# A change to a kernel

A Trainium2 kernel in Tile. Each change is traced through the code before it is run; then its result is given, and at the end why.

## The inputs

From the reference program:

~~~python
D_MODEL = 2048
BATCH = 1
SEQ = 256
DEPTH = 2
ATT_HEAD_DIM = 64
ATT_SLOTS = 8
DILATION_PAIRS = ((128, 1), (512, 4), (2048, 16))
N_DIL = len(DILATION_PAIRS)
ATT_HEADS = ATT_SLOTS * N_DIL
ATT_WIDTH = ATT_HEADS * ATT_HEAD_DIM
ATT_OUT = ATT_SLOTS * ATT_HEAD_DIM
SSD_HEAD_DIM = 64
SSD_INNER = D_MODEL // 2
SSD_HEADS = SSD_INNER // SSD_HEAD_DIM
SSD_GROUPS = 2
SSD_HPG = SSD_HEADS // SSD_GROUPS
SSD_STATE = 128
SSD_CONV = 5
SSD_CHUNK = 128
CONV_CH = SSD_INNER + 2 * SSD_GROUPS * SSD_STATE
POOL_WINDOWS = (2, 4, 8, 16)
POOL_GROUP = D_MODEL // 16
POOL_WIDTH = POOL_GROUP * len(POOL_WINDOWS)
MIX_WIDTH = ATT_OUT + SSD_INNER + POOL_WIDTH
IN_SIZES = (ATT_WIDTH, ATT_WIDTH, ATT_WIDTH, SSD_INNER, CONV_CH, 2 * SSD_HEADS, POOL_WIDTH)
IN_WIDTH = sum(IN_SIZES)
D_FF = -(-8 * D_MODEL // (3 * 256)) * 256
RMS_EPS = 1e-6
NEG_INF = -1e30
kernel_name = "hybrid_dilated_ssd_pool_encoder"
_drawn_inputs = setup_inputs
def setup_inputs(seed: int = 0) -> dict:
    key = jax.random.key(seed)
    ks = jax.random.split(key, 20)
    f32 = jnp.float32
    nrm = lambda k, shape, scale: jax.random.normal(k, shape, f32) * scale
    dt0 = jnp.exp(jax.random.uniform(ks[6], (DEPTH, 2, SSD_HEADS), f32) * (math.log(0.1) - math.log(0.001))
                  + math.log(0.001))
    return {
        "x": nrm(ks[0], (BATCH, SEQ, D_MODEL), 1.0),
        "norm1_w": 1.0 + nrm(ks[1], (DEPTH, D_MODEL), 0.02),
        "w_in": nrm(ks[2], (DEPTH, D_MODEL, IN_WIDTH), D_MODEL ** -0.5),
        "conv_w": nrm(ks[3], (DEPTH, SSD_CONV, CONV_CH), SSD_CONV ** -0.5),
        "conv_b": nrm(ks[4], (DEPTH, CONV_CH), 0.02),
        "dt_bias": dt0 + jnp.log(-jnp.expm1(-dt0)),
        "a_log": jnp.log(jax.random.uniform(ks[7], (DEPTH, 2, SSD_HEADS), f32, 1.0, 16.0)),
        "d_skip": 1.0 + nrm(ks[8], (DEPTH, SSD_HEADS), 0.02),
        "ssd_norm_w": 1.0 + nrm(ks[9], (DEPTH, SSD_INNER), 0.02),
        "pool_w": nrm(ks[10], (DEPTH, len(POOL_WINDOWS), POOL_GROUP, POOL_GROUP), POOL_GROUP ** -0.5),
        "pool_scale": 1.0 + nrm(ks[11], (DEPTH, POOL_WIDTH), 0.02),
        "w_out": nrm(ks[12], (DEPTH, MIX_WIDTH, D_MODEL), MIX_WIDTH ** -0.5),
        "norm2_w": 1.0 + nrm(ks[13], (DEPTH, D_MODEL), 0.02),
        "w_gate": nrm(ks[14], (DEPTH, D_MODEL, D_FF), D_MODEL ** -0.5),
        "w_up": nrm(ks[15], (DEPTH, D_MODEL, D_FF), D_MODEL ** -0.5),
        "w_down": nrm(ks[16], (DEPTH, D_FF, D_MODEL), D_FF ** -0.5),
        "final_norm_w": 1.0 + nrm(ks[17], (D_MODEL,), 0.02),
    }
def setup_inputs(seed=0):
    import zlib
    import numpy as np
    out = dict(_drawn_inputs(seed))
    spreads = {}
    factors = {'d_skip': 6.145,
     'ssd_norm_w': 3.456,
     'pool_scale': 5.417,
     'norm2_w': 3.356,
     'final_norm_w': 2.826}
    for name, (base, spread) in spreads.items():
        noise = np.random.default_rng([zlib.crc32(name.encode()), seed]).standard_normal(out[name].shape)
        drawn = base * np.exp(spread * noise) if base else spread * noise
        out[name] = __import__('jax').numpy.asarray(drawn.astype(out[name].dtype))
    for name, factor in factors.items():
        out[name] = (out[name] * factor).astype(out[name].dtype)
    return out
~~~

## The kernel

This version passes the check below.

~~~python
from contextlib import ExitStack
import numpy as np
import concourse.bass as bass
import concourse.tile as tile
from concourse import mybir
F32 = mybir.dt.float32
F32R = mybir.dt.float32r
AF = mybir.ActivationFunctionType
ALU = mybir.AluOpType
L = 2
T = 256
KT = 16
D = 2048
DFF = 5632
PARTS = (4, 4, 3)
ATT = 1536
INNER = 1024
EPS = 1e-6
SLOT_D = [2.0 ** (-(s + 1) / 3.0) for s in range(8)]
GROUP_C = [2.0 ** (-8.0 * g / 3.0) for g in range(3)]
P_N1, P_N2, P_CW, P_CB, P_SN, P_PS, P_DT, P_NUM = 0, 16, 32, 92, 104, 112, 116, 118
C_U, C_ONE, C_LW, C_ID, C_QS, C_NUM = 0, 128, 256, 384, 512, 516
LEAD = 3
RAW_AHEAD = 2
HELD = 2
HEADS_AT = 6
CONV_ORDER = (8, 9, 10, 11, 0, 1, 2, 3, 4, 5, 6, 7)
MIX_ATT = (8, 9, 10, 14)
MIX_POOL = (15, 13, 12, 11)
def trunk(ctx, tc, xT, xin, wall, par, fin, dsk, plw, cst, dtab, rcnt, out):
    nc = tc.nc
    PE, ACT, DVE, POOL = nc.tensor, nc.scalar, nc.vector, nc.gpsimd
    const = ctx.enter_context(tc.tile_pool(name="const", bufs=1))
    xres = ctx.enter_context(tc.tile_pool(name="xres", bufs=2))
    rawp = ctx.enter_context(tc.tile_pool(name="rawp", bufs=3))
    hlp = ctx.enter_context(tc.tile_pool(name="hlp", bufs=LEAD + 2))
    s2 = ctx.enter_context(tc.tile_pool(name="s2", bufs=38))
    s1 = ctx.enter_context(tc.tile_pool(name="s1", bufs=10))
    pp = ctx.enter_context(tc.tile_pool(name="pp", bufs=4))
    ep = ctx.enter_context(tc.tile_pool(name="ep", bufs=8))
    sm = ctx.enter_context(tc.tile_pool(name="sm", bufs=2))
    accp = ctx.enter_context(tc.tile_pool(name="accp", bufs=4, space=bass.MemoryType.PSUM))
    auxp = ctx.enter_context(tc.tile_pool(name="auxp", bufs=4, space=bass.MemoryType.PSUM))
    drp = ctx.enter_context(tc.tile_pool(name="drp", bufs=2, space=bass.MemoryType.DRAM))
    ctx.enter_context(tc.manual_schedule())
    def t2(name, dt=F32):
        return s2.tile([128, 512], dt, tag="t2", name=name)
    def t1(name, dt=F32):
        return s1.tile([128, 256], dt, tag="t1", name=name)
    def t3(name, dt=F32):
        return ep.tile([128, 3, T], dt, tag="e", name=name)
    def bank(name):
        return auxp.tile([128, 512], F32, tag="aux", name=name)
    units = []
    off = 0
    def add(kind, l, j, n=KT, **kw):
        nonlocal off
        w = n * 128
        units.append(dict(kind=kind, l=l, j=j, n=n, w=w, src=wall[off:off + 128 * w].rearrange("(p w) -> p w", p=128), **kw))
        off += 128 * w
    def build_units():
        for l in range(L):
            for j in range(8):
                add("z", l, j, q=j % 4, nq=4)
            add("dt", l, 0)
            for j in CONV_ORDER:
                add("xbc", l, j)
            for j in range(12):
                add("v", l, j, q=j % 4, nq=4)
            for j in range(24):
                add("qk", l, j)
            for j in (3, 2, 1, 0):
                add("u", l, j)
            for n in range(HELD):
                for q in range(3):
                    add("out", l, n, q=q, nq=4)
            for n in range(HELD):
                add("out", l, n, q=3, nq=4)
            for n in range(HELD, 4):
                for q in range(4):
                    add("out", l, n, q=q, nq=4)
            f0 = 0
            for p, nf in enumerate(PARTS):
                for f in range(f0, f0 + nf):
                    for kind in ("gate", "up"):
                        for q in range(4):
                            add(kind, l, f, q=q, nq=4)
                for n in range(4):
                    for q in range(nf):
                        add("down", l, n, q=q, nq=nf, part=p, f0=f0)
                f0 += nf
    build_units()
    NU = len(units)
    raw = {}
    halves = {}
    def load(i):
        if i < NU:
            u = units[i]
            raw[i] = rawp.tile([128, 2048], F32, tag="raw", name="raw")[:, :u["w"]]
            if i == 0:
                for c in range(0, 2048, 512):
                    nc.sync.dma_start(raw[i][:, c:c + 512], u["src"][:, c:c + 512])
            else:
                nc.sync.dma_start(raw[i], u["src"])
    def prep(hx):
        i, h = divmod(hx, 2)
        if i >= NU:
            return
        n = units[i]["n"]
        s = slice(0, (n + 1) // 2 * 128) if h == 0 else slice((n + 1) // 2 * 128, n * 128)
        w = s.stop - s.start
        hi = hlp.tile([128, 1024], F32R, tag="hi", name="whi")[:, :w]
        lo = hlp.tile([128, 1024], F32R, tag="lo", name="wlo")[:, :w]
        q = 512 if i == 0 else 1024
        for c in range(0, w, q):
            e = min(c + q, w)
            r = raw[i][:, s.start + c:s.start + e]
            ACT.copy(hi[:, c:e], r)
            DVE.tensor_tensor(lo[:, c:e], r, hi[:, c:e].bitcast(F32), op=ALU.subtract)
        halves[hx] = (hi, lo)
    xs = [xres.tile([128, D], F32, tag="xs", name="xs") for _ in range(2)]
    xt = {}
    def x_load(k):
        for kk in range(k, k + 4, 2):
            t = t2("xt")
            nc.sync.dma_start(t.rearrange("p (a b) -> p a b", a=2), xT[:, kk:kk + 2])
            xt[kk], xt[kk + 1] = t[:, :T], t[:, T:]
    epst = const.tile([128, 1], F32, name="epst")
    DVE.memset(epst, EPS)
    warm = const.tile([128, 1], F32, name="warm")
    ACT.activation(warm, epst, AF.Square)
    pr = const.tile([128, L, P_NUM], F32, name="pr")
    nc.sync.dma_start(pr, par)
    for i in range(RAW_AHEAD):
        x_load(4 * i)
        load(i)
    cs = const.tile([128, C_NUM], F32, name="cs")
    ds = const.tile([128, L, 16], F32, name="ds")
    dtb = const.tile([128, 2, 512], F32, name="dtb")
    def const_load(n):
        if n == 0:
            nc.sync.dma_start(cs, cst)
        elif n == 12:
            for c in range(2):
                nc.sync.dma_start(xs[c], xin[c])
        elif n == 4:
            nc.gpsimd.dma_start(ds, dsk.partition_broadcast(128))
            nc.sync.dma_start(dtb, dtab)
    triU = cs[:, C_U:C_U + 128]
    triL = cs[:, C_LW:C_LW + 128]
    ones = cs[:, C_ONE:C_ONE + 128]
    ident = cs[:, C_ID:C_ID + 128]
    st = {}
    def xpair(k, l, off, v=None):
        if k == 0:
            st["xp"] = [None] * KT
        t = t2("xp", F32R)
        v = xt[k] if v is None else v
        w = pr[:, l, off + k:off + k + 1]
        ACT.activation(t[:, :T], v, AF.Copy, scale=w)
        DVE.scalar_tensor_tensor(t[:, T:], v, w, t[:, :T].bitcast(F32), op0=ALU.mult, op1=ALU.subtract)
        st["xp"][k] = t
    def residual(n, accs):
        for c in range(2):
            x = xs[c][:, n * 512:n * 512 + 512]
            DVE.tensor_tensor(x, x, accs[c], op=ALU.add)
    def squares(n):
        if n == 0:
            st["ssq"] = sm.tile([128, 8], F32, name="ssq", bufs=1)
        for c in range(2):
            q = t2("sq")
            ACT.activation(q, xs[c][:, n * 512:n * 512 + 512], AF.Square, accum_out=st["ssq"][:, c * 4 + n:c * 4 + n + 1])
    def xtrans_feat(n, l, off, half):
        p = bank("xf")
        for b in range(2):
            f = (4 * n + 2 * half + b) * 128
            for c in range(2):
                PE.transpose(p[:, b * T + c * 128:b * T + c * 128 + 128], xs[c][:, f:f + 128], ident)
                yield
        for b in range(2):
            xpair(4 * n + 2 * half + b, l, off, p[:, b * T:b * T + T])
    def rstd_cols():
        r = sm.tile([128, T + 4], F32, name="rbc", bufs=1)
        q = r[:, T:T + 2]
        DVE.tensor_reduce(q, st["ssq"].rearrange("p (c n) -> p c n", c=2), axis=mybir.AxisListType.X, op=ALU.add)
        ACT.activation(q, q, AF.Sqrt, scale=1.0 / D, bias=epst)
        DVE.reciprocal(q, q)
        st["r"] = r
    def rstd_rows():
        r = st["r"]
        p = bank("rr")
        for c in range(2):
            PE.matmul(p[:, c * 128:c * 128 + 128], lhsT=r[:, T + c:T + c + 1].to_broadcast([128, 128]), rhs=ident,
                      start=True, stop=True)
            yield
        ACT.copy(r[:, :T], p[:, :T])
    def rstd_parity():
        r = st["r"]
        p = bank("rp")
        for c in range(2):
            PE.matmul(p[:, c:c + 1], lhsT=r[:, c:T:2], rhs=ident[:, :1], start=True, stop=True)
            yield
        DVE.tensor_copy(r[:, T + 2:T + 4], p[:, :2])
    def sqacc(k):
        if k == 0:
            st["sa"] = t1("sa")
            ACT.activation(st["sa"], xt[0], AF.Square)
        else:
            q = t1("sq")
            ACT.activation(q, xt[k], AF.Square)
            (DVE if k == KT - 1 else POOL).tensor_tensor(st["sa"], st["sa"], q, op=ALU.add)
    def stats_pe():
        p = bank("ss")
        sa = st["sa"]
        PE.matmul(p[:, :T], lhsT=ones, rhs=sa, start=True, stop=True)
        for c in range(2):
            PE.matmul(p[:, T + c:T + c + 1], lhsT=sa[:, c * 128:(c + 1) * 128], rhs=ones[:, :1],
                      start=True, stop=True)
            PE.matmul(p[:, T + 2 + c:T + 3 + c], lhsT=sa[:, c::2], rhs=ones[:, :1], start=True, stop=True)
        r = sm.tile([128, T + 4], F32, name="rbc", bufs=1)
        ACT.activation(r, p[:, :T + 4], AF.Sqrt, scale=1.0 / D, bias=epst)
        DVE.reciprocal(r, r)
        st["r"] = r
    def comb(acc, name="cd"):
        c = t1("cc")
        ACT.copy(c, acc[:, T:])
        d = t1(name)
        DVE.tensor_tensor(d, acc[:, :T], c, op=ALU.add)
        return d
    def weights(i, k):
        nh = (units[i]["n"] + 1) // 2
        hi, lo = halves[2 * i + k // nh]
        c = slice((k % nh) * 128, (k % nh) * 128 + 128)
        return hi[:, c], lo[:, c]
    def mm_tile(acc, w, rhs, first, last):
        hi, lo = w
        if not last:
            PE.matmul(acc, lhsT=hi, rhs=rhs, start=first, stop=False)
            side_slot()
        PE.matmul(acc[:, T:], lhsT=lo, rhs=rhs[:, :T], start=False, stop=False)
        side_slot()
        if last:
            PE.matmul(acc, lhsT=hi, rhs=rhs, start=False, stop=True)
    def mm_feature(i, operand, n, mid):
        acc = accp.tile([128, 512], F32, tag="acc", name="acc")
        for k in range(n):
            mid(k)
            mm_tile(acc, weights(i, k), operand(k), k == 0, k == n - 1)
        del halves[2 * i], halves[2 * i + 1]
        return acc
    def mm_token(i, operand, parity, mid):
        u = units[i]
        q, nq = u["q"], u["nq"]
        key = u["kind"], u["j"] if u["kind"] not in ("z", "v") else u["j"] // 4
        if q == 0:
            st["tacc", key] = [accp.tile([128, 512], F32, tag="acc", name="acc") for _ in range(2)]
        accs = st["tacc", key]
        for kk in range(4):
            for k in range(4 * kk, 4 * kk + 4):
                mid(k)
            hi, lo = halves[2 * i + kk // 2]
            s = slice((kk % 2) * 512, (kk % 2) * 512 + 512)
            xk = operand(4 * q + kk)
            for c in range(2):
                if parity:
                    xh, xl = xk[:, c:T:2], xk[:, T + c:2 * T:2]
                else:
                    xh, xl = xk[:, c * 128:c * 128 + 128], xk[:, T + c * 128:T + c * 128 + 128]
                a = accs[c]
                first, last = (q == 0 and kk == 0), (q == nq - 1 and kk == 3)
                PE.matmul(a, lhsT=xh, rhs=hi[:, s], start=first, stop=False)
                PE.matmul(a, lhsT=xh, rhs=lo[:, s], start=False, stop=False)
                side_slot()
                PE.matmul(a, lhsT=xl, rhs=hi[:, s], start=False, stop=last)
                side_slot()
        del halves[2 * i], halves[2 * i + 1]
        return st.pop(("tacc", key)) if q == nq - 1 else None
    sched = {}
    def at(step, fn, *a, pos=6):
        sched.setdefault(step, []).append((pos, fn, a))
    active = []
    def run_side(step, k):
        todo = [t for t in sched.get(step, []) if t[0] == k]
        if todo:
            sched[step] = [t for t in sched[step] if t[0] != k]
            if not sched[step]:
                del sched[step]
        for _, fn, a in todo:
            g = fn(*a)
            if g is not None:
                active.append(g)
    def side_slot():
        if active:
            try:
                next(active[0])
            except StopIteration:
                active.pop(0)
                side_slot()
    def side_flush():
        while active:
            side_slot()
    def dt_evac(l, acc):
        S = st["ssd"]
        r = st["r"]
        c = t1("dc")
        ACT.copy(c[:32], acc[:32, T:])
        ta, tb = t3("dta"), t3("dtb")
        x, w, u = (ta[:, n] for n in range(3))
        ln, e, da = (tb[:, n] for n in range(3))
        DVE.tensor_tensor(x[:32], acc[:32, :T], c[:32], op=ALU.add)
        DVE.tensor_tensor(x[:32], x[:32], r[:32, :T], op=ALU.mult)
        DVE.tensor_scalar(x[:32], x[:32], pr[:32, l, P_DT:P_DT + 1], None, op0=ALU.add)
        DVE.scalar_tensor_tensor(w[:32], x[:32], -1.0, x[:32], op0=ALU.mult, op1=ALU.min)
        S.update(xv=x, w=w, u=u, ln=ln, ev=e, da=da)
    def dt_exp(l):
        S = st["ssd"]
        w = S["w"]
        ACT.activation(w[:32], w[:32], AF.Exp)
        ea = sm.tile([128, 1], F32, name="ea")
        ACT.activation(ea[:32], pr[:32, l, P_DT + 1:P_DT + 2], AF.Exp)
        S["ea"] = ea
    def dt_ln():
        S = st["ssd"]
        u, ln = S["u"], S["ln"]
        DVE.tensor_scalar(u[:32], S["w"][:32], 1.0, None, op0=ALU.add)
        ACT.activation(ln[:32], u[:32], AF.Ln)
    def dt_fin():
        S = st["ssd"]
        x, w, u, ea, ln, e, da = (S.pop(n) for n in ("xv", "w", "u", "ea", "ln", "ev", "da"))
        DVE.tensor_scalar(e[:32], u[:32], -1.0, None, op0=ALU.add)
        DVE.tensor_tensor(e[:32], w[:32], e[:32], op=ALU.subtract)
        DVE.reciprocal(u[:32], u[:32])
        DVE.tensor_tensor(e[:32], e[:32], u[:32], op=ALU.mult)
        DVE.tensor_tensor(e[:32], e[:32], ln[:32], op=ALU.add)
        dt = w
        DVE.scalar_tensor_tensor(dt[:32], x[:32], 0.0, e[:32], op0=ALU.max, op1=ALU.add)
        DVE.tensor_scalar(da[:32], dt[:32], ea[:32], -1.0, op0=ALU.mult, op1=ALU.mult)
        S["dt"], S["da"] = dt, da
    def dt_cols():
        S = st["ssd"]
        p = bank("dtp")
        for n, src in enumerate((S["dt"], S["da"])):
            for c in range(2):
                o = (2 * n + c) * 32
                PE.transpose(p[:, o:o + 32], src[:32, c * 128:(c + 1) * 128], ident[:32, :32])
                yield
        dc = sm.tile([128, 4, 32], F32, name="dcol")
        DVE.tensor_copy(dc, p[:, :128].rearrange("p (a b) -> p a b", a=4))
        S["dcol"] = dc
        del S["dt"], S["da"]
    def cumsums():
        S = st["ssd"]
        dc = S["dcol"]
        p = bank("cum")
        for c in range(2):
            a = dc[:, 2 + c]
            PE.matmul(p[:, c * 32:c * 32 + 16], lhsT=triU, rhs=a[:, :16], start=True, stop=True)
            yield
            PE.matmul(p[:, c * 32 + 16:c * 32 + 32], lhsT=triL, rhs=a[:, 16:], start=True, stop=True)
            yield
        PE.matmul(p[:, 64:80], lhsT=ones, rhs=dc[:, 2, :16], start=True, stop=True)
        yield
        PE.matmul(p[:, 80:96], lhsT=ones, rhs=dc[:, 3, 16:], start=True, stop=True)
        yield
        q = bank("cumr")
        for c in range(2):
            a = dc[:, 2 + c]
            PE.matmul(q[:16, c * 128:c * 128 + 128], lhsT=a[:, :16], rhs=triU, start=True, stop=True)
            yield
            PE.matmul(q[:16, T + c * 128:T + c * 128 + 128], lhsT=a[:, 16:], rhs=triL, start=True, stop=True)
            yield
        ac = sm.tile([128, 2, 32], F32, name="acol")
        DVE.tensor_copy(ac, p[:, :64].rearrange("p (a b) -> p a b", a=2))
        nb = sm.tile([128, 32], F32, name="nbias")
        DVE.tensor_tensor(nb[:, :16], p[:, 64:80], ac[:, 0, :16], op=ALU.subtract)
        DVE.tensor_tensor(nb[:, 16:], p[:, 80:96], ac[:, 1, 16:], op=ALU.subtract)
        rows = t2("rows")
        ACT.copy(rows[:16], q[:16])
        dr = drp.tile([16, 512], F32, name="rowd")
        nc.gpsimd.dma_start(dr, rows[:16])
        S.update(ac=ac, nb=nb, dr=dr)
    def conv(l, j, acc):
        S = st["ssd"]
        d = comb(acc)
        pad = pp.tile([128, 272], F32, tag="pad", name="pad")
        POOL.memset(pad[:, 0:2], 0.0)
        POOL.memset(pad[:, T + 2:T + 4], 0.0)
        POOL.tensor_tensor(pad[:, 2:T + 2], d, st["r"][:, :T], op=ALU.mult)
        S["pad", j] = pad
    def conv_tap0(l, j):
        S = st["ssd"]
        a = t1("cv")
        w = P_CW + 5 * j
        ACT.activation(a, S["pad", j][:, 0:T], AF.Copy, scale=pr[:, l, w:w + 1])
        S["cv", j] = a
    def conv_taps(l, j):
        S = st["ssd"]
        pad, a = S.pop(("pad", j)), S["cv", j]
        w = P_CW + 5 * j
        for m in range(1, 5):
            DVE.scalar_tensor_tensor(a, pad[:, m:m + T], pr[:, l, w + m:w + m + 1], a, op0=ALU.mult, op1=ALU.add)
    def conv_silu(l, j):
        S = st["ssd"]
        if j < 8:
            o = t1("xf")
            S["xf", j] = o
        else:
            g = (j - 8) % 2
            if j < 10:
                S["bc", g] = t2("bc")
            o = S["bc", g][:, (j - 8) // 2 * T:(j - 8) // 2 * T + T]
        ACT.activation(o, S.pop(("cv", j)), AF.Silu, bias=pr[:, l, P_CB + j:P_CB + j + 1])
    def cb(g):
        S = st["ssd"]
        bc = S.pop(("bc", g))
        p = bank("cb")
        for c in range(2):
            PE.matmul(p[:, c * T:(c + 1) * T], lhsT=bc[:, c * 128:(c + 1) * 128], rhs=bc[:, T:], start=True, stop=True)
            yield
        m = t2("cbm")
        m2 = t1("cbm2")
        DVE.tensor_tensor(m[:, :T], p[:, :T], cs[:, C_U:C_U + T], op=ALU.mult)
        DVE.tensor_tensor(m[:, T:T + 128], p[:, T + 128:], triU, op=ALU.mult)
        DVE.tensor_tensor(m[:, T + 128:], p[:, :128], triL, op=ALU.mult)
        DVE.tensor_tensor(m2, p[:, T:], cs[:, C_ONE:C_ONE + T], op=ALU.mult)
        S["cb", g] = (m, m2)
    def xtrans(j):
        S = st["ssd"]
        xf = S.pop(("xf", j))
        g = j // 4
        if j % 4 == 0:
            for c in range(2):
                S["x", c, g] = t2("xs")
        p = bank("xt")
        for c in range(2):
            PE.transpose(p[:, c * 128:(c + 1) * 128], xf[:, c * 128:(c + 1) * 128], ident)
            yield
        o = (j % 4) * 128
        ACT.copy(S["x", 0, g][:, o:o + 128], p[:, :128])
        DVE.tensor_copy(S["x", 1, g][:, o:o + 128], p[:, 128:256])
    def row_load(h):
        S = st["ssd"]
        t = t2("rowb")
        nc.gpsimd.dma_start(t, S["dr"][h].partition_broadcast(128))
        S["row", h] = t
    def decay(h):
        S = st["ssd"]
        row = S.pop(("row", h))
        e = t3("e").rearrange("p a (c b) -> p (a c) b", c=2)
        ac = S["ac"]
        f, b = h, 16 + h
        POOL.tensor_scalar(e[:, 0], row[:, 0:128], ac[:, 0, f:f + 1], 0.0, op0=ALU.subtract, op1=ALU.min)
        POOL.tensor_scalar(e[:, 2], row[:, 128:256], ac[:, 1, f:f + 1], 0.0, op0=ALU.subtract, op1=ALU.min)
        POOL.tensor_scalar(e[:, 3], row[:, 256:384], ac[:, 0, b:b + 1], 0.0, op0=ALU.subtract, op1=ALU.min)
        POOL.tensor_scalar(e[:, 5], row[:, 384:512], ac[:, 1, b:b + 1], 0.0, op0=ALU.subtract, op1=ALU.min)
        S["e", h] = (e, row)
    def decay_exp(h):
        S = st["ssd"]
        e, row = S["e", h]
        nb = S["nb"]
        f, b = h, 16 + h
        ACT.activation(e[:, 1], row[:, 128:256], AF.Exp, bias=nb[:, f:f + 1])
        ACT.activation(e[:, 4], row[:, 256:384], AF.Exp, bias=nb[:, b:b + 1])
        for o in (0, 3):
            v = e[:, o:o + 3:2]
            ACT.activation(v, v, AF.Exp)
        S["e", h] = e
    def gmat(h):
        S = st["ssd"]
        e = S["e", h]
        m, m2 = S["cb", h // 8]
        dc = S["dcol"]
        f, b = h, 16 + h
        def stt(o, s, msk):
            DVE.scalar_tensor_tensor(o, o, s, msk, op0=ALU.mult, op1=ALU.mult)
        ef = e.rearrange("p a b -> p (a b)")
        stt(ef[:, 0:256], dc[:, 0, f:f + 1], m[:, 0:256])
        stt(ef[:, 256:384], dc[:, 1, f:f + 1], m[:, 256:384])
        stt(ef[:, 384:512], dc[:, 0, b:b + 1], m[:, 384:512])
        stt(ef[:, 512:768], dc[:, 1, b:b + 1], m2)
        DVE.tensor_tensor(e[:, 0:3:2], e[:, 0:3:2], e[:, 3:6:2], op=ALU.add)
    def ymm(h):
        S = st["ssd"]
        e = S.pop(("e", h))
        g, hh = divmod(h, 8)
        if hh == 0:
            S["y", g] = [bank("y") for _ in range(2)]
        s = slice(hh * 64, hh * 64 + 64)
        x0, x1 = S["x", 0, g][:, s], S["x", 1, g][:, s]
        for c, (b0, b1) in enumerate(((0, 4), (1, 2))):
            y = S["y", g][c]
            PE.matmul(y[:, s], lhsT=e[:, b0], rhs=x0, start=True, stop=False)
            yield
            PE.matmul(y[:, s], lhsT=e[:, b1], rhs=x1, start=False, stop=True)
            yield
    def z_evac(g, accs):
        S = st["ssd"]
        for c in range(2):
            z = t2("zs")
            ACT.activation(z, accs[c], AF.Silu, scale=st["r"][:, T + c:T + c + 1])
            S["z", c, g] = z
    def gate_skip(l, g):
        S = st["ssd"]
        for c in range(2):
            x = S["x", c, g].rearrange("p (h e) -> p h e", h=8)
            POOL.tensor_tensor(x, x, ds[:, l, g * 8:g * 8 + 8].to_broadcast([128, 8, 64]), op=ALU.mult)
    def gate_mul(g):
        S = st["ssd"]
        ss = S["ss", g] = sm.tile([128, 2], F32, name="yss")
        for c in range(2):
            x, z = S.pop(("x", c, g)), S["z", c, g]
            DVE.tensor_tensor(x, S["y", g][c], x, op=ALU.add)
            DVE.tensor_tensor(z, z, x, op=ALU.mult)
            ACT.activation(x, z, AF.Square, accum_out=ss[:, c:c + 1])
        S.pop(("y", g))
    def gate_norm(g):
        S = st["ssd"]
        q = sm.tile([128, 2], F32, name="ysq")
        ACT.activation(q, S.pop(("ss", g)), AF.Sqrt, scale=1.0 / 512, bias=epst)
        rr = sm.tile([128, 2], F32, name="yr")
        DVE.reciprocal(rr, q)
        for c in range(2):
            z = S["z", c, g]
            DVE.tensor_scalar(z, z, rr[:, c:c + 1], None, op0=ALU.mult)
    def gate2(l, g, half):
        S = st["ssd"]
        p = bank("yt")
        for b in range(2):
            o = (2 * half + b) * 128
            for c in range(2):
                PE.transpose(p[:, b * T + c * 128:b * T + c * 128 + 128], S["z", c, g][:, o:o + 128], ident)
                yield
        for b in range(2):
            kt = g * 4 + 2 * half + b
            t = t2("mix", F32R)
            w = pr[:, l, P_SN + kt:P_SN + kt + 1]
            v = p[:, b * T:(b + 1) * T]
            ACT.activation(t[:, :T], v, AF.Copy, scale=w)
            DVE.scalar_tensor_tensor(t[:, T:], v, w, t[:, :T].bitcast(F32), op0=ALU.mult, op1=ALU.subtract)
            st["mix"][kt] = t
        if half == 1:
            for c in range(2):
                del S["z", c, g]
    def v_evac(g, accs):
        for c in range(2):
            t = t2("v")
            col = T + c if g == 0 else T + 2 + c
            ACT.activation(t, accs[c], AF.Copy, scale=st["r"][:, col:col + 1])
            st["v", g, c] = t
    def qk_evac(pair, m, acc):
        if m % 3 == 0:
            st["qk", pair, m // 3] = t3("qk")
        d = comb(acc)
        o = st["qk", pair, m // 3][:, m % 3]
        if m < 3:
            DVE.scalar_tensor_tensor(o, d, cs[:, C_QS + pair:C_QS + pair + 1], st["r"][:, :T],
                                     op0=ALU.mult, op1=ALU.mult)
        else:
            DVE.tensor_tensor(o, d, st["r"][:, :T], op=ALU.mult)
    def qk_split(pair, sl):
        q, k = st["qk", pair, 0], st["qk", pair, 1]
        a, b = (slice(64 * n, 64 * n + 64) for n in (sl, 1 - sl))
        qs, kh, kl = t3("qs", F32R), t3("kh", F32R), t3("kl", F32R)
        POOL.memset(kl[b].bitcast(F32), 0.0)
        ACT.copy(qs[a], q[a])
        ACT.copy(kh[a], k[a])
        ACT.copy(kh[b], k[a])
        DVE.tensor_tensor(qs[b], q[a], qs[a].bitcast(F32), op=ALU.subtract)
        DVE.tensor_tensor(kl[a], k[a], kh[a].bitcast(F32), op=ALU.subtract)
        st["qks", pair, sl] = (qs, kh, kl)
        if sl == 1:
            del st["qk", pair, 0], st["qk", pair, 1]
    def att_a(pair, c):
        p = [bank("sc") for _ in range(2)]
        for sl in range(2):
            qs, kh, kl = st["qks", pair, sl]
            for o, n, m in ((0, T, 0), (T, 128, 1), (T + 128, 128, 2)):
                for kx in (kh, kl):
                    PE.matmul(p[sl][:, o:o + n], lhsT=qs[:, m, c::2], rhs=kx[:, m] if m == 0 else kx[:, m, c::2],
                              start=(kx is kh), stop=(kx is kl))
                    yield
        if c == 1:
            for sl in range(2):
                del st["qks", pair, sl]
        for sl in range(2):
            s = t2("s")
            mx = sm.tile([128, 4], F32, tag="mx", name="mx", bufs=6)
            DVE.tensor_tensor_reduce(s, p[sl], dtb[:, c], scale=SLOT_D[2 * pair + sl], scalar=-3e38, op0=ALU.add,
                                     op1=ALU.max, accum_out=mx[:, 0:1])
            DVE.tensor_scalar(mx[:, 1:2], mx[:, 0:1], -1.0, None, op0=ALU.mult)
            ACT.activation(s, s, AF.Exp, bias=mx[:, 1:2], accum_out=mx[:, 2:3])
            st["p", pair, sl, c] = (s, mx)
    def att_b(pair, sl, c):
        s, mx = st["p", pair, sl, c]
        p = bank("pt")
        for b in range(4):
            PE.transpose(p[:, b * 128:b * 128 + 128], s[:, b * 128:b * 128 + 128], ident)
            yield
        t = t2("pts")
        ACT.copy(t, p)
        st["p", pair, sl, c] = (t, mx)
    def att_c(pair, sl, c):
        t, mx = st.pop(("p", pair, sl, c))
        if sl == 0 and c == 0:
            st["o", pair] = t1("o")
        p = bank("op")
        s = slice((2 * pair + sl) * 64, (2 * pair + sl) * 64 + 64)
        vs = (st["v", 0, 0], st["v", 0, 1], st["v", 1, c], st["v", 2, c])
        for b in range(4):
            PE.matmul(p[:, :64], lhsT=t[:, b * 128:b * 128 + 128], rhs=vs[b][:, s], start=(b == 0), stop=(b == 3))
            yield
        o = c * 128 + sl * 64
        DVE.reciprocal(mx[:, 3:4], mx[:, 2:3])
        DVE.tensor_scalar(st["o", pair][:, o:o + 64], p[:, :64], mx[:, 3:4], None, op0=ALU.mult)
    def att_d(pair):
        o = st.pop(("o", pair))
        p = bank("ot")
        for c in range(2):
            PE.transpose(p[:, c * 128:c * 128 + 128], o[:, c * 128:c * 128 + 128], ident)
            yield
        t = t2("mix", F32R)
        pv = p[:, :T].rearrange("p (c j) -> p j c", c=2)
        hv = t[:, :T].rearrange("p (j c) -> p j c", c=2)
        lv = t[:, T:].rearrange("p (j c) -> p j c", c=2)
        ACT.copy(hv, pv)
        DVE.tensor_tensor(lv, pv, hv.bitcast(F32), op=ALU.subtract)
        st["mix"][MIX_ATT[pair]] = t
        if pair == 3:
            for g in range(3):
                for c in range(2):
                    del st["v", g, c]
    def pool_load(l):
        t = t2("plw")
        nc.gpsimd.dma_start(t, plw[l])
        st["plw"] = t
        st["rc"] = [t2("rc") for _ in range(2)]
        for n in range(2):
            nc.gpsimd.dma_start(st["rc"][n], rcnt[n].partition_broadcast(128))
    def pool_evac(g, acc):
        d = comb(acc)
        up = pp.tile([128, 272], F32, tag="pad", name="pad")
        POOL.memset(up[:, 0:8], 0.0)
        POOL.memset(up[:, T + 8:T + 16], 0.0)
        DVE.tensor_tensor(up[:, 8:T + 8], d, st["r"][:, :T], op=ALU.mult)
        a = up
        lo, hi = 0, 272
        for m in range(g + 1):
            b = pp.tile([128, 272], F32, tag="pad2", name="pad2", bufs=2)
            sh = (1, 0) if m == 0 else (1 << (m - 1), 1 << (m - 1))
            lo, hi = lo + sh[0], hi - sh[1]
            POOL.tensor_tensor(b[:, lo:hi], a[:, lo - sh[0]:hi - sh[0]], a[:, lo + sh[1]:hi + sh[1]], op=ALU.add)
            a = b
        m = t1("pm")
        POOL.tensor_tensor(m, a[:, 8:T + 8], st["rc"][g // 2][:, (g % 2) * T:(g % 2) * T + T], op=ALU.mult)
        POOL.tensor_tensor(m, m, up[:, 8:T + 8], op=ALU.subtract)
        st["pm", g] = m
    def pool_mm(l, g):
        m = st.pop(("pm", g))
        p = bank("pl")
        PE.matmul(p[:, :T], lhsT=st["plw"][:, g * 128:g * 128 + 128], rhs=m, start=True, stop=True)
        yield
        t = t2("mix", F32R)
        w = pr[:, l, P_PS + g:P_PS + g + 1]
        ACT.activation(t[:, :T], p[:, :T], AF.Copy, scale=w)
        DVE.scalar_tensor_tensor(t[:, T:], p[:, :T], w, t[:, :T].bitcast(F32), op0=ALU.mult, op1=ALU.subtract)
        st["mix"][MIX_POOL[g]] = t
        if g == 0:
            del st["plw"], st["rc"]
    def ff_up(f, accs):
        st["fv"] = []
        for c in range(2):
            v = t2("fv")
            DVE.scalar_tensor_tensor(v, accs[c], st["r"][:, T + c:T + c + 1], st["sg"][c], op0=ALU.mult, op1=ALU.mult)
            st["fv"].append(v)
        del st["sg"]
    def ff_trans(f, half, fv):
        p = bank("ft")
        for b in range(2):
            o = (2 * half + b) * 128
            for c in range(2):
                PE.transpose(p[:, b * T + c * 128:b * T + c * 128 + 128], fv[c][:, o:o + 128], ident)
                yield
        for b in range(2):
            t = t2("ffp", F32R)
            v = p[:, b * T:b * T + T]
            ACT.copy(t[:, :T], v)
            DVE.tensor_tensor(t[:, T:], v, t[:, :T].bitcast(F32), op=ALU.subtract)
            st["ff", 4 * f + 2 * half + b] = t
    def fin_load():
        st["fw"] = [t2("fw") for _ in range(4)]
        for n in range(4):
            nc.gpsimd.dma_start(st["fw"][n], fin[n * 512:n * 512 + 512].partition_broadcast(128))
    def fin_weight(n):
        for c in range(2):
            x = xs[c][:, n * 512:n * 512 + 512]
            POOL.tensor_tensor(x, x, st["fw"][n], op=ALU.mult)
    def final():
        q = sm.tile([128, 2], F32, name="fsq")
        DVE.tensor_reduce(q, st["ssq"].rearrange("p (c n) -> p c n", c=2), axis=mybir.AxisListType.X, op=ALU.add)
        ACT.activation(q, q, AF.Sqrt, scale=1.0 / D, bias=epst)
        r = sm.tile([128, 2], F32, name="fr")
        DVE.reciprocal(r, q)
        for c in range(2):
            x = xs[c][:, 1536:]
            DVE.scalar_tensor_tensor(x, x, r[:, c:c + 1], st["fw"][3], op0=ALU.mult, op1=ALU.mult)
            (nc.sync if c == 0 else nc.scalar).dma_start(out[c][:, 1536:], x)
        for c, a, b, on_act in ((0, 0, 512, True), (1, 0, 512, False), (0, 512, 1024, True), (1, 512, 1536, False),
                                (0, 1024, 1536, True)):
            x = xs[c][:, a:b]
            if on_act:
                ACT.activation(x, x, AF.Copy, scale=r[:, c:c + 1])
            else:
                DVE.tensor_scalar(x, x, r[:, c:c + 1], None, op0=ALU.mult)
            nc.sync.dma_start(out[c][:, a:b], x)
    def evac(i, acc):
        u = units[i]
        kind, l, j = u["kind"], u["l"], u["j"]
        if kind == "dt":
            dt_evac(l, acc)
            at(i + 2, dt_exp, l, pos="b")
            at(i + 3, dt_ln, pos="b")
            at(i + 4, dt_fin, pos="a")
            at(i + 5, dt_cols)
            at(i + 7, cumsums)
            st["mix"] = [None] * 16
        elif kind == "xbc":
            conv(l, j, acc)
            at(i + 2, conv_tap0, l, j, pos="c")
            at(i + 3, conv_taps, l, j, pos="a")
            at(i + 4, conv_silu, l, j, pos="b")
            if j < 8:
                at(i + 5, xtrans, j)
            elif j == 11:
                at(i + 5, cb, 0)
                at(i + 6, cb, 1)
            if j == HEADS_AT:
                b = i + 2
                for h in range(16):
                    at(b + h - (0 if h == 0 else 1), row_load, h, pos="a")
                    at(b + h + 1, decay, h, pos="a")
                    at(b + h + 1, decay_exp, h, pos="b")
                    at(b + h + 2, gmat, h, pos="b")
                    at(b + h + 3, ymm, h)
                b += 1
                for g in range(2):
                    at(b + 8 * g + 10, gate_skip, l, g, pos="a")
                    at(b + 8 * g + 11, gate_mul, g, pos="c")
                    at(b + 8 * g + 12, gate_norm, g, pos="b")
                    at(b + 8 * g + 13, gate2, l, g, 0)
                    at(b + 8 * g + 14, gate2, l, g, 1)
        elif kind == "z":
            if j == 3:
                st["ssd"] = {}
            if j % 4 == 3:
                if i == 3:
                    at(i + 2, z_evac, 0, acc, pos="c")
                else:
                    z_evac(j // 4, acc)
        elif kind == "v":
            if j % 4 == 3:
                v_evac(j // 4, acc)
        elif kind == "qk":
            pair, m = divmod(j, 6)
            qk_evac(pair, m, acc)
            if m == 5:
                b = i + 3 if pair == 0 else i + 2
                at(i + 1, qk_split, pair, 0, pos="d")
                at(i + 2, qk_split, pair, 1, pos="a")
                for c in range(2):
                    at(b + c, att_a, pair, c, pos=9)
                    for sl in range(2):
                        at(b + c + 1, att_b, pair, sl, c, pos=5)
                        at(b + c + 2, att_c, pair, sl, c, pos=2)
                at(b + 4, att_d, pair, pos=1)
        elif kind == "u":
            if j == 3:
                pass
            pool_evac(j, acc)
            at(i + 2, pool_mm, l, j, pos=11)
        elif kind == "out":
            residual(j, acc)
            squares(j)
            at(i + 2, xtrans_feat, j, l, P_N2, 0, pos=2)
            at(i + 2, xtrans_feat, j, l, P_N2, 1, pos=10)
            if j == 3:
                at(i + 3, rstd_cols, pos="b")
        elif kind == "gate":
            st["sg"] = []
            for c in range(2):
                s = t2("sg")
                ACT.activation(s, acc[c], AF.Silu, scale=st["r"][:, T + c:T + c + 1])
                st["sg"].append(s)
        elif kind == "up":
            ff_up(j, acc)
            fv = st.pop("fv")
            at(i + 2, ff_trans, j, 0, fv, pos=2)
            at(i + 2, ff_trans, j, 1, fv, pos=10)
        elif kind == "down":
            residual(j, acc)
            if u["part"] == len(PARTS) - 1:
                squares(j)
                if l + 1 < L:
                    at(i + 2, xtrans_feat, j, l + 1, P_N1, 0, pos=2)
                    at(i + 2, xtrans_feat, j, l + 1, P_N1, 1, pos=10)
                    if j == 3:
                        at(i + 3, rstd_cols, pos="b")
                        at(i + 4, rstd_rows, pos=2)
                        at(i + 5, rstd_parity, pos=2)
                else:
                    if j == 0:
                        ACT.activation(warm, epst, AF.Sqrt)
                        fin_load()
                    if j < 3:
                        fin_weight(j)
            if j == 3:
                for f in range(4 * u["f0"], 4 * (u["f0"] + u["nq"])):
                    del st["ff", f]
    for k in range(4):
        xpair(k, 0, P_N1)
    prep(0)
    prep(1)
    prev = None
    for i, u in enumerate(units):
        kind, l, j = u["kind"], u["l"], u["j"]
        if i + RAW_AHEAD < 4:
            x_load(4 * (i + RAW_AHEAD))
        load(i + RAW_AHEAD)
        const_load(i)
        run_side(i, "a")
        if i < 3:
            for k in range(4 * i + 4, 4 * i + 8):
                xpair(k, 0, P_N1)
        for h in (2 * i + 2, 2 * i + 3, 2 * i + 4):
            if 2 <= h < 8 and h == 2 * i + 4 or h > 8 and h == 2 * i + 2:
                continue
            prep(h)
        run_side(i, "b")
        if i < 4:
            for k in range(4 * i, 4 * i + 4):
                sqacc(k)
        if prev is not None:
            evac(i - 1, prev)
        run_side(i, "c")
        run_side(i, "d")
        if kind == "qk" and j == 12:
            pool_load(l)
        mid = lambda k, step=i: run_side(step, k)
        if kind in ("z", "v", "out", "gate", "up", "down"):
            if kind == "out":
                operand = lambda k: st["mix"][k]
            elif kind == "down":
                operand = lambda k, f0=u["f0"]: st["ff", 4 * f0 + k]
            else:
                operand = lambda k: st["xp"][k]
            prev = mm_token(i, operand, kind == "v" and j >= 4, mid)
        else:
            prev = mm_feature(i, lambda k: st["xp"][k], u["n"], mid)
        side_flush()
        assert i not in sched, (i, sched[i])
        if l == 0 and kind == "z" and j == 4:
            stats_pe()
            xt.clear()
    evac(NU - 1, prev)
    final()
def _constants():
    p = np.arange(128)
    c = np.zeros((128, C_NUM), np.float32)
    c[:, C_U:C_U + 128] = p[:, None] <= p[None, :]
    c[:, C_ONE:C_ONE + 128] = 1.0
    c[:, C_LW:C_LW + 128] = p[:, None] >= p[None, :]
    c[:, C_ID:C_ID + 128] = np.eye(128)
    for j in range(4):
        c[:64, C_QS + j] = 0.125 / SLOT_D[2 * j]
        c[64:, C_QS + j] = 0.125 / SLOT_D[2 * j + 1]
    d = np.full((128, 2, 512), -1e30, np.float64)
    for k in range(2):
        t = 2 * p + k
        s = np.arange(T)
        r = np.abs(t[:, None] - s[None, :])
        d[:, k, :T] = np.where(r <= 64, -r * GROUP_C[0], -1e30)
        r = np.abs(t[:, None] - t[None, :])
        d[:, k, T:T + 128] = np.where(r % 4 == 0, -r * GROUP_C[1], -1e30)
        d[:, k, T + 128:] = np.where(r % 16 == 0, -r * GROUP_C[2], -1e30)
    s = np.arange(T)
    n = [np.minimum(s + w // 2, T) - np.maximum(s - w // 2, 0) for w in (2, 4, 8, 16)]
    rc = (1.0 / np.stack(n)).astype(np.float32).reshape(2, 512)
    return c, d.astype(np.float32), rc
def _feature(w):
    k, n = w.shape[0] // 128, w.shape[1] // 128
    return w.reshape(k, 128, n, 128).transpose(2, 1, 0, 3).reshape(n, 128, k * 128)
def _token(w):
    q, n = w.shape[0] // 512, w.shape[1] // 512
    return w.reshape(q, 4, 128, n, 512).transpose(3, 0, 2, 1, 4).reshape(n, q, 128, 2048)
def _pack(inp):
    out = []
    put = lambda a: out.append(np.ascontiguousarray(a).reshape(-1))
    for l in range(L):
        w = inp["w_in"][l]
        q, k, v, z, xbc, dt, u = np.split(w, np.cumsum([ATT, ATT, ATT, INNER, 1536, 32])[:6], axis=1)
        put(_token(z))
        dtp = np.zeros((D, 128), np.float32)
        dtp[:, :32] = dt
        put(_feature(dtp))
        put(_feature(xbc)[list(CONV_ORDER)])
        put(_token(v))
        qf, kf = _feature(q), _feature(k)
        for p in range(4):
            put(qf[[p, 4 + p, 8 + p]])
            put(kf[[p, 4 + p, 8 + p]])
        put(_feature(u)[::-1])
        rows = [None] * KT
        for n in range(8):
            rows[n] = 4 + n
        for n in range(4):
            rows[MIX_ATT[n]] = n
            rows[MIX_POOL[n]] = 12 + n
        o = _token(inp["w_out"][l].reshape(KT, 128, D)[rows].reshape(D, D))
        for n in range(HELD):
            put(o[n][:3])
        for n in range(HELD):
            put(o[n][3])
        put(o[HELD:])
        g, up = _token(inp["w_gate"][l]), _token(inp["w_up"][l])
        gu = np.stack([g, up], axis=1)
        f0 = 0
        for n in PARTS:
            put(gu[f0:f0 + n])
            put(_token(inp["w_down"][l][f0 * 512:(f0 + n) * 512]))
            f0 += n
    return np.concatenate(out)
def kernel(**inputs):
    import concourse.bacc as bacc
    from concourse.bass_utils import run_bass_kernel_spmd
    inp = {k: np.ascontiguousarray(v) for k, v in inputs.items()}
    wall = _pack(inp)
    par = np.zeros((128, L, P_NUM), np.float32)
    for l in range(L):
        def cols(a):
            return a.reshape(-1, 128).T
        par[:, l, P_N1:P_N1 + 16] = cols(inp["norm1_w"][l])
        par[:, l, P_N2:P_N2 + 16] = cols(inp["norm2_w"][l])
        par[:, l, P_CW:P_CW + 60] = inp["conv_w"][l].reshape(5, 12, 128).transpose(2, 1, 0).reshape(128, 60)
        par[:, l, P_CB:P_CB + 12] = cols(inp["conv_b"][l])
        par[:, l, P_SN:P_SN + 8] = cols(inp["ssd_norm_w"][l])
        par[:, l, P_PS:P_PS + 4] = cols(inp["pool_scale"][l])
        par[:32, l, P_DT] = inp["dt_bias"][l].reshape(32)
        par[:32, l, P_DT + 1] = inp["a_log"][l].reshape(32)
    cst, dtab, rcnt = _constants()
    arrays = dict(
        xT=np.ascontiguousarray(inp["x"][0].reshape(T, KT, 128).transpose(2, 1, 0)),
        xin=inp["x"][0].reshape(2, 128, D), wall=wall, par=par,
        fin=inp["final_norm_w"],
        dsk=inp["d_skip"],
        plw=np.ascontiguousarray(inp["pool_w"].transpose(0, 2, 1, 3).reshape(L, 128, 512)),
        cst=cst, dtab=dtab, rcnt=rcnt,
    )
    nc = bacc.Bacc("TRN2", target_bir_lowering=False, num_devices=1)
    aps = [nc.dram_tensor(n, a.shape, mybir.dt.from_np(a.dtype), kind="ExternalInput").ap() for n, a in arrays.items()]
    aps.append(nc.dram_tensor("out", (2, 128, D), F32, kind="ExternalOutput").ap())
    with tile.TileContext(nc) as tc, ExitStack() as ctx:
        trunk(ctx, tc, *aps)
    r = run_bass_kernel_spmd(nc, [arrays], core_ids=[0])
    return np.ascontiguousarray(r.results[0]["out"].reshape(1, T, D))
~~~

## The check

Each version is built for the chip and then run in the instruction-level simulator with its race detector on. The run must end, and the outputs must be finite and agree with the reference within bounds. A version can fail by a data race, a semaphore race, a deadlock, NaN or inf, wrong values, a read of memory that it has not written, or a refusal by the build. The simulator fills memory that was never written with NaN and refuses most reads of bytes that still belong to an earlier tile. Tile gives a tile its slot at its first write; tiles of one tag take their slots in the order in which the code first writes them, while other ready work may be reordered; a deadlock over slots is found when the kernel is built.

## Change 1, to the kernel above

~~~diff
--- before.py
+++ after.py
@@ -557,31 +557,16 @@
                                      op0=ALU.mult, op1=ALU.mult)
         else:
             DVE.tensor_tensor(o, d, st["r"][:, :T], op=ALU.mult)
-    def qk_split(pair, sl):
+    def att_a(pair, c):
         q, k = st["qk", pair, 0], st["qk", pair, 1]
-        a, b = (slice(64 * n, 64 * n + 64) for n in (sl, 1 - sl))
-        qs, kh, kl = t3("qs", F32R), t3("kh", F32R), t3("kl", F32R)
-        POOL.memset(kl[b].bitcast(F32), 0.0)
-        ACT.copy(qs[a], q[a])
-        ACT.copy(kh[a], k[a])
-        ACT.copy(kh[b], k[a])
-        DVE.tensor_tensor(qs[b], q[a], qs[a].bitcast(F32), op=ALU.subtract)
-        DVE.tensor_tensor(kl[a], k[a], kh[a].bitcast(F32), op=ALU.subtract)
-        st["qks", pair, sl] = (qs, kh, kl)
-        if sl == 1:
+        p = [bank("sc") for _ in range(2)]
+        for o, n, m in ((0, T, 0), (T, 128, 1), (T + 128, 128, 2)):
+            for sl in range(2):
+                a = slice(64 * sl, 64 * sl + 64)
+                PE.matmul(p[sl][:, o:o + n], lhsT=q[a, m, c::2], rhs=k[a, m] if m == 0 else k[a, m, c::2],
+                          start=True, stop=True)
+        if c == 1:
             del st["qk", pair, 0], st["qk", pair, 1]
-    def att_a(pair, c):
-        p = [bank("sc") for _ in range(2)]
-        for sl in range(2):
-            qs, kh, kl = st["qks", pair, sl]
-            for o, n, m in ((0, T, 0), (T, 128, 1), (T + 128, 128, 2)):
-                for kx in (kh, kl):
-                    PE.matmul(p[sl][:, o:o + n], lhsT=qs[:, m, c::2], rhs=kx[:, m] if m == 0 else kx[:, m, c::2],
-                              start=(kx is kh), stop=(kx is kl))
-                    yield
-        if c == 1:
-            for sl in range(2):
-                del st["qks", pair, sl]
         for sl in range(2):
             s = t2("s")
             mx = sm.tile([128, 4], F32, tag="mx", name="mx", bufs=6)
@@ -589,35 +574,32 @@
                                      op1=ALU.max, accum_out=mx[:, 0:1])
             DVE.tensor_scalar(mx[:, 1:2], mx[:, 0:1], -1.0, None, op0=ALU.mult)
             ACT.activation(s, s, AF.Exp, bias=mx[:, 1:2], accum_out=mx[:, 2:3])
-            st["p", pair, sl, c] = (s, mx)
+            DVE.reciprocal(mx[:, 3:4], mx[:, 2:3])
+            DVE.tensor_scalar(s, s, mx[:, 3:4], None, op0=ALU.mult)
+            st["p", pair, sl, c] = s
     def att_b(pair, sl, c):
-        s, mx = st["p", pair, sl, c]
+        s = st["p", pair, sl, c]
         p = bank("pt")
         for b in range(4):
             PE.transpose(p[:, b * 128:b * 128 + 128], s[:, b * 128:b * 128 + 128], ident)
             yield
         t = t2("pts")
         ACT.copy(t, p)
-        st["p", pair, sl, c] = (t, mx)
-    def att_c(pair, sl, c):
-        t, mx = st.pop(("p", pair, sl, c))
-        if sl == 0 and c == 0:
-            st["o", pair] = t1("o")
-        p = bank("op")
-        s = slice((2 * pair + sl) * 64, (2 * pair + sl) * 64 + 64)
+        st["p", pair, sl, c] = t
+    def att_c(pair, c):
+        if c == 0:
+            st["op", pair] = bank("op")
+        p = st["op", pair]
+        pt = [st.pop(("p", pair, sl, c)) for sl in range(2)]
         vs = (st["v", 0, 0], st["v", 0, 1], st["v", 1, c], st["v", 2, c])
         for b in range(4):
-            PE.matmul(p[:, :64], lhsT=t[:, b * 128:b * 128 + 128], rhs=vs[b][:, s], start=(b == 0), stop=(b == 3))
-            yield
-        o = c * 128 + sl * 64
-        DVE.reciprocal(mx[:, 3:4], mx[:, 2:3])
-        DVE.tensor_scalar(st["o", pair][:, o:o + 64], p[:, :64], mx[:, 3:4], None, op0=ALU.mult)
-    def att_d(pair):
-        o = st.pop(("o", pair))
-        p = bank("ot")
-        for c in range(2):
-            PE.transpose(p[:, c * 128:c * 128 + 128], o[:, c * 128:c * 128 + 128], ident)
-            yield
+            for sl in range(2):
+                h = (2 * pair + sl) * 64
+                PE.matmul(p[64 * sl:64 * sl + 64, c * 128:c * 128 + 128], lhsT=vs[b][:, h:h + 64],
+                          rhs=pt[sl][:, b * 128:b * 128 + 128], start=(b == 0), stop=(b == 3))
+        if c == 0:
+            return
+        del st["op", pair]
         t = t2("mix", F32R)
         pv = p[:, :T].rearrange("p (c j) -> p j c", c=2)
         hv = t[:, :T].rearrange("p (j c) -> p j c", c=2)
@@ -764,14 +746,11 @@
             qk_evac(pair, m, acc)
             if m == 5:
                 b = i + 3 if pair == 0 else i + 2
-                at(i + 1, qk_split, pair, 0, pos="d")
-                at(i + 2, qk_split, pair, 1, pos="a")
                 for c in range(2):
                     at(b + c, att_a, pair, c, pos=9)
                     for sl in range(2):
                         at(b + c + 1, att_b, pair, sl, c, pos=5)
-                        at(b + c + 2, att_c, pair, sl, c, pos=2)
-                at(b + 4, att_d, pair, pos=1)
+                    at(b + c + 2, att_c, pair, c, pos=2)
         elif kind == "u":
             if j == 3:
                 pass
~~~

### Trace

**Step 1. The diff.**
- `qk_split` goes: three `t3` tiles per slot head (tag "e"), a POOL memset, and the ACT and DVE splits.
- `att_a` becomes a plain function: six fp32 matmuls with K=64 into two "aux" banks, no `yield`. The tag "t2" tiles `s` remain.
- The normalisation by `mx[:, 3:4]` moves into `att_a`.
- `att_b` stays a generator and stores only `t`.
- `att_c` is plain, once per c. It writes partition halves of a bank kept in `st["op", pair]`. The `t1("o")` tile goes.
- `att_d` goes. Its tail runs in `att_c` at c=1, so "mix" is made at b+3.
- The `at` calls for `qk_split` and `att_d` go.

**Step 2. Operands of `att_a`.** `q[a, m, c::2]` is [64,128] and `k[a, m]` is [64,256], both starting at partition 0 or 64. The product is q·k over the head's 64 rows, which is what hi/lo gave. Could two row tiles meet in one bank? sl=0 writes only `p[0]`, sl=1 only `p[1]`, and two live tiles are two banks. The PSUM page of the Trainium skill names the hazard only within one bank. Closed by `p[sl][:, o:o + n]`.

**Step 3. `att_c` values and written bits.** lhsT is v [128,64], rhs is transposed p [128,128], and the output is [64,128] at partition 64·sl: features by tokens, the layout that `att_d` transposed into. The sl=0 and sl=1 groups interleave in one bank with `start=(b == 0)`. The PSUM page gives bits per bank and 32-partition quadrant, and halves 0-63 and 64-127 share no quadrant. The c=1 start clears bits only, after c=0 has stopped. Scaling p before the product gives the same quotient. Values are right.

**Step 4. The held "op" bank.** Pair 0: the last qk unit is I=38, so b=41. First writes: step 43 op, pt, pt, yt (gate2 at pos 6), then step 44 `att_c(0, 1)` at pos 2 before yt. That is four banks for four slots. Pair 3 gives op, pt, pt, pl, then `att_c`. No fifth bank is asked for while op is open.

**Step 5. Tag "e" and `mx`.** The qk tiles of pair 0 are written from steps 34 and 37 and now read until step 42. After the first come e13, e14, e15, then three qk tiles up to step 43: under 8. `mx` lives more briefly. Both close.

**Step 6. Emission order of att_b against att_a.** Old `att_a` was a generator, queued in `active` behind both `att_b` generators, so tag "t2" was first written in the order pts, pts, s, s. Is that still so? Take step b+1. `mid(5)` queues both `att_b`. `mm_tile` gives two `side_slot` calls per k, so k=5..8 gives eight. Calls 1-4 are the transposes of sl=0. Call 5 ends that generator (`ACT.copy(t, p)`, pts0) and recurses into the first transpose of sl=1. Calls 6-8 are its other three. The copy of sl=1 is due at call 9. But `mid(9)` comes first and runs `att_a(pair, 1)` whole, since no `yield` defers it. New order of first writes: pts0, s(0,1), s(1,1), pts1.

**Step 7. Does the order matter? Tag "t2" has 38 slots.** Pair 2: qk units are 33..56, its last is 50, b=52. Live t2 tiles at step 53:
- xp: 16, read by every qk and u unit up to 60.
- v: 6, until pair 3.
- SSD "mix": 8, until the out units.
- attention "mix" of pairs 0 and 1: 2.
- `plw` and two `rc`, loaded at j=12 (step 45): 3.

The sum is 35. cbm, rowb, zs and the SSD xs have had their last access by then.

**Step 8. Step 53 by hand.** s(0,0) and s(1,0) make 37. Their transposes are all issued by call 8, so both can be released. pts0 makes 36. `att_a(2, 1)` then writes s(0,1): 37, and s(1,1): 38. Then pts1 for (sl=1, c=0) is the 39th. It cannot overtake the two s tiles: tiles of a tag are first written in code order, and its ACT copy also stands behind their Exp calls.

**Step 9. Who can free a slot?**
- s(0,1), s(1,1): last read by the `att_b` transposes of step 54, pos 5.
- pts0: last read in `att_c(2, 0)` of step 54, pos 2, at b=3.
- xp: after unit 60. v, mix, plw, rc: also long after step 54.

PE runs in order. In `att_c(2, 0)` the first matmul reads pts0; the second, b=0 and sl=1, reads `pt[1]`, which is pts1. PE stops there. The b=3 read of pts0 and the pos 5 transposes are behind it. pts1 waits for a slot, and every slot waits for PE beyond the matmul that waits for pts1. This is a cycle.

**Step 10. Did the old order escape it with the same count?** Old demand was also 39: 35 + pts0 + pts1 + s + s. There the 39th was s(1,1), a DVE write. PE could go on through step 53 into step 54, pos 2: weight half 108 was prepared at step 52. Old `att_c(2, 0, 0)` needed only pts0, and its four matmuls freed it. So the old kernel stalled briefly without a cycle, and the margin was in the order that the change reverses.

**Step 11. Earlier pairs.** Pair 0 at step 42: xp 16, v 6, mix 4, z 2 = 28, ample. Pair 1 at step 47: 16+6+8+1+3 = 34, plus 4 = 38, exactly fits. Pair 2 of layer 0 is the first to exceed.

**Step 12. Other places.** "mix" one step earlier follows the last reads of pts in emission. `del st["v", g, c]` at pair 3, c=1 follows the last use. `run_side` accepts a None return. No other fault was found.

**Step 13. Forecast.** Values, banks and tile positions hold. The fault met first, and on every schedule that keeps the order of one tag and, as `tc.manual_schedule()` does here, the order of each engine, is the slot cycle over "t2" at pair 2, layer 0: pts1 needs a 39th slot, and its own reader blocks all releases. The build should report a deadlock.

Verdict before the run: it deadlocks (chance of passing: 5 in 100).

### Result

The version deadlocked.

~~~text
DeadlockException: Deadlock detected!
Tile raw_3611 (needed by I-3612, InstDMACopy from kernel.py::104) is waiting for a slot of tag 'raw' (without tag= or offset=, a tile's tag is its name) of pool 'rawp' (bufs=3); all of that tag's slots are held by raw_3396, raw_3480, raw_3551.
Tile pts_3465 (needed by I-3466, InstTensorCopy from kernel.py::587) is waiting for a slot of tag 't2' of pool 's2' (bufs=38); all of that tag's slots are held by mix_2248, mix_2251, mix_2325, mix_2328, mix_2804, mix_2807, mix_2847, mix_2868, mix_2871, mix_3198, plw_2904, pts_3432, rc_2906, rc_2907, s_3450, s_3457, v_1610, v_1612, v_1837, v_1839, v_2063, v_2065, xp_118, xp_121, xp_124, xp_127, xp_149, xp_152, xp_155, xp_158, xp_212, xp_215, xp_218, xp_221, xp_270, xp_273, xp_276, xp_279.
If the tiles on a line above must be live at the same time, raise bufs= for their tag or give some of them another tag.
  line 939, in kernel: with tile.TileContext(nc) as tc, ExitStack() as ctx:
~~~

## Trying a fix

Steps 6 to 9 found it: pts_3465 is pts1 of pair 2, refused by the 38 't2' holders, among them pts_3432, s_3450 and s_3457. raw_3611 is likely stalled behind it. `att_a` without `yield` overtakes the second `att_b`; the repair tried here restores its place in `active`.

~~~diff
--- before.py
+++ after.py
@@ -566,4 +566,5 @@
                 PE.matmul(p[sl][:, o:o + n], lhsT=q[a, m, c::2], rhs=k[a, m] if m == 0 else k[a, m, c::2],
                           start=True, stop=True)
+                yield
         if c == 1:
             del st["qk", pair, 0], st["qk", pair, 1]
~~~

As a generator, `att_a` waits behind both `att_b`, so both pts tiles are written first. At step 53 the 39th request is then s(1,1), and `att_c(2, 0)` can free both pts. Pair 3 is the tighter place: rc[1] is last read at step 59, leaving 35 tiles beside four transient ones. The op bank then shares four slots with sc, sc and pl, which just fits. No space is added. Chance of passing: 89 in 100.

The patched version passed the check.

The run confirms that the patched version builds, ends without a reported race and gives values within the bounds; it was not run on a chip. The patch cures the cycle and gives up only the plain form of `att_a`. The forecast's four transient tiles at pair 3 leave out the g=3 mix of `pool_mm`, queued at step 59, pos 11. The run printed no slot counts, and the printed code shows no second place to mend.

## Why change 1 failed

Tiles of one tag are first written in the order of the code, as the check states, and under this kernel's `tc.manual_schedule()` PE issues its instructions in the order of the code. Where PE's order is fixed in this way, a tile left waiting for a slot must therefore not be read on PE ahead of the reads that would free one.

Before the change two things protected these lines: `att_a` was a generator queued behind both `att_b`, and `att_c` for sl=0 needed only the first pts.

On a chip. The build stops while the instructions are being ordered, so no program exists and nothing reaches a chip.

The trace in hindsight. The forecast of the trace was right, and by the right cause. Step 6 decided it, with the eight side slots before `mid(9)`; steps 7 to 9 turned that order into a cycle. The first result settles that pts1 finds no slot. Step 10's account of the first kernel agrees with its pass, though no run shows its stall. Steps 2 and 3, on values and written bits, were out of reach of the stopped build; the pass of the patched version agrees with steps 2 to 5, on banks and tag "e" too.

To carry over. When a side generator becomes a plain call, recount which tiles of a shared tag are first written before the still queued generators finish. Then check that, where `manual_schedule` keeps PE in the order of the code, the tile left without a slot is not read on PE ahead of the reads that would free one.
